# A change to a kernel

A Trainium2 kernel in Tile. Each change is traced through the code before it is run; then its result is given, and at the end why.

## The inputs

From the reference program:

~~~python
D_MODEL = 1024
BATCH = 1
SEQ = 512
DEPTH = 1
DEC_BATCH = 1
DEC_SEQ = 2048
PAST_LEN = 128
N_HEADS = 16
N_KV_HEADS = 4
HEAD_DIM = 64
ATTN_WIDTH = N_HEADS * HEAD_DIM
KV_WIDTH = N_KV_HEADS * HEAD_DIM
WINDOW = 128
BLOCK = 128
ROPE_THETA = 10000.0
POOL_WIDTH = D_MODEL
POOL_WINDOWS = (2, 4, 8, 16)
N_POOL_GROUPS = 4
POOL_GROUP = POOL_WIDTH // N_POOL_GROUPS
N_BRANCHES = 2
RMS_EPS = 1e-6
NEG_INF = -1e30
IN_WIDTH = 2 * POOL_WIDTH + 2 * ATTN_WIDTH + 2 * KV_WIDTH + N_BRANCHES * D_MODEL
kernel_name = "hybrid_pool_swa_gated_encoder"
_drawn_inputs = setup_inputs
def setup_inputs(seed: int = 0) -> dict:
    key = jax.random.key(seed)
    ks = jax.random.split(key, 12)
    f32 = jnp.float32
    nrm = lambda k, shape, s: jax.random.normal(k, shape, f32) * s
    return {
        "x_prompt": nrm(ks[0], (BATCH, SEQ, D_MODEL), 1.0),
        "x_sample": nrm(ks[1], (DEC_BATCH, DEC_SEQ, D_MODEL), 1.0),
        "norm_pre": 1.0 + nrm(ks[2], (DEPTH, D_MODEL), 0.05),
        "w_in": nrm(ks[3], (DEPTH, D_MODEL, IN_WIDTH), D_MODEL ** -0.5),
        "w_pool_group": nrm(ks[4], (DEPTH, N_POOL_GROUPS, POOL_GROUP, POOL_GROUP), POOL_GROUP ** -0.5),
        "pool_scale": 1.0 + nrm(ks[5], (DEPTH, POOL_WIDTH), 0.1),
        "w_pool_proj": nrm(ks[6], (DEPTH, POOL_WIDTH, D_MODEL), POOL_WIDTH ** -0.5),
        "attn_sink": nrm(ks[7], (DEPTH, N_HEADS), 1.0),
        "w_attn_proj": nrm(ks[8], (DEPTH, ATTN_WIDTH, D_MODEL), ATTN_WIDTH ** -0.5),
        "w_out": nrm(ks[9], (DEPTH, D_MODEL, D_MODEL), D_MODEL ** -0.5),
        "norm_post": 1.0 + nrm(ks[10], (DEPTH, D_MODEL), 0.05),
    }
def setup_inputs(seed=0):
    import zlib
    import numpy as np
    out = dict(_drawn_inputs(seed))
    spreads = {}
    factors = {'attn_sink': 8.0}
    for name, (base, spread) in spreads.items():
        noise = np.random.default_rng([zlib.crc32(name.encode()), seed]).standard_normal(out[name].shape)
        drawn = base * np.exp(spread * noise) if base else spread * noise
        out[name] = __import__('jax').numpy.asarray(drawn.astype(out[name].dtype))
    for name, factor in factors.items():
        out[name] = (out[name] * factor).astype(out[name].dtype)
    return out
~~~

## The kernel

This version passes the check below. Parts that the changes do not touch are left out, as marked.

~~~python
from contextlib import ExitStack
import numpy as np
import concourse.bass as bass
import concourse.tile as tile
from concourse import mybir
from concourse._compat import with_exitstack
F32 = mybir.dt.float32
F32R = mybir.dt.float32r
BF16 = mybir.dt.bfloat16
AF = mybir.ActivationFunctionType
ALU = mybir.AluOpType
PSUM = bass.MemoryType.PSUM
DRAM = bass.MemoryType.DRAM
D = 1024
SP, SS = 512, 2048
TOK = SP + SS
NKT = 8
TB = 512
HD = 64
NKV = 4
WIN = 128
NEG = -1e30
EPS = 1e-6
POOLW = (2, 4, 8, 16)
NPAIR = 26
BLOCKS = ((0, 768), (768, 1664), (1664, 2560))
HALF = 448
ORDER = ("M1", "M6", "M2", "M5", "M7", "M3", "M4")
WOP = {"M1": "A11", "M2": "A12", "M3": "S4", "M4": "A22", "M5": "S1", "M6": "S2", "M7": "S3"}
XOP = {"M1": "B11", "M2": "B21", "M3": "B22", "M4": "T4", "M5": "T1", "M6": "T2", "M7": "T3"}
SOPS = ("S2", "S1", "S3", "S4")
XS = ("B11", "T2", "B21", "T1", "T3", "B22", "T4")
NX = 7 * 2 * 4 * HALF
TILES = 7
S_AT, T_AT, V_AT, PERIOD = (0, 1, 3, 5), (3, 5, 8), (9, 11, 13), 12
CUTS = (28, 46, 64)
PUTS0, PUTS = (8, 14, 20, 26, 40, 44, 60, 62), (2, 5, 8, 11, 16, 20, 44, 48)
TASKS = ((62, 166), (36, 164), (36, 176))
NLATE, LATE1 = 5, 4
NW, NZ, NH, NR = 7, 6, 4, 3
@with_exitstack
def encoder(ctx, tc, a, out):
    nc = tc.nc
    V, A, G, T = nc.vector, nc.scalar, nc.gpsimd, nc.tensor
    const = ctx.enter_context(tc.tile_pool(name="const", bufs=1))
    sb = ctx.enter_context(tc.tile_pool(name="sb", bufs=1))
    ps = ctx.enter_context(tc.tile_pool(name="ps", bufs=1, space=PSUM))
    dr = ctx.enter_context(tc.tile_pool(name="dr", bufs=1, space=DRAM))
    PS = {"g": 2, "s": 3, "t": 2, "o": 1}
    def psum(tag):
        return ps.tile([128, 512], F32, tag=tag, bufs=PS[tag], name="ps_" + tag)
    def ztile(dt=F32):
        return sb.tile([128, 1024], dt, tag="z", bufs=NZ, name="z")
    def htile():
        return sb.tile([128, 512], F32, tag="h", bufs=NH, name="h")
    def utile():
        return sb.tile([128, 512], F32, tag="u", bufs=4, name="u")
    def stile():
        return sb.tile([128, 512], F32, tag="s", bufs=2, name="s")
    def rtile():
        return sb.tile([128, 1536], F32, tag="R", bufs=NR, name="R")
    def qtile(dt=F32):
        return sb.tile([128, 2048], dt, tag="Q", bufs=2, name="Q")
    def half_tile():
        return sb.tile([128, 512], F32, tag="A21", bufs=2, name="A21")
    def rope_tile():
        return sb.tile([128, 2, 896], F32, tag="rope", bufs=1, name="rope")
    def row_tile():
        return sb.tile([128, 896], F32, tag="rbc", bufs=1, name="rbc")
    def wtile():
        return sb.tile([128, 2, 512], F32R, tag="w", bufs=NW, name="w")
    def load(shape, src, tag):
        t = const.tile(shape, F32, tag=tag, name=tag)
        nc.sync.dma_start(t, src)
        return t
    def move(dst, src):
        nc.sync.dma_start(dst.bitcast(F32), src.bitcast(F32))
    def store(dst, src):
        G.dma_start(dst.bitcast(F32), src.bitcast(F32))
    def scratch(name, shape, dt=F32):
        return dr.tile(shape, dt, tag=name, bufs=1, name=name)
    def hi_lo(hi, lo, src):
        A.copy(hi, src)
        V.tensor_sub(lo, src, hi.bitcast(F32))
    arena = const.tile([128, NX], F32R, tag="arena", name="arena")
    def region(off, *shape):
        n = int(np.prod(shape))
        x = arena[:, off:off + n]
        if len(shape) == 2:
            x = x.rearrange("p (a b) -> p a b", a=shape[0])
        return x
    mhalf = const.tile([128, 8], F32, tag="mhalf", name="mhalf")
    V.memset(mhalf, -0.5)
    ones = const.tile([128, 1], F32, tag="ones", name="ones")
    V.memset(ones, 1.0)
    rcol = const.tile([128, TOK // 128], F32, tag="rcol", name="rcol")
    xrow = [scratch(f"t{s}_{k}", [128, 4 * (b - a_)]) if s else None for s, (a_, b) in enumerate(BLOCKS) for k in range(4)]
    n0 = BLOCKS[0][1]
    rawu = [scratch(f"rawu{f}", [128, n0 + 24]) for f in range(8)]
    rawg = [scratch(f"rawg{f}", [128, n0]) for f in range(8)]
    ucarry = const.tile([128, 8, 16], F32, tag="ucarry", name="ucarry")
    gcarry = const.tile([128, 8, 8], F32, tag="gcarry", name="gcarry")
    cst = {"mask": const.tile([128, 384], F32, tag="mask", name="mask")}
    wp = [scratch(f"wpool{f}", [128, 1024]) for f in range(8)]
    swd = [scratch(f"sw{p}", [128, 2048]) for p in range(NPAIR)]
    qd = [scratch(f"q{kv}", [128, 4, TOK]) for kv in range(NKV)]
    kd = scratch("k", [128, NKV, TOK])
# ... lines 108 to 114 left out
    def mm3(o, xs, ys, start, stop, more=False):
        T.matmul(o, lhsT=xs[0], rhs=ys[0], start=start, stop=False, skip_group_check=more)
        T.matmul(o, lhsT=xs[0], rhs=ys[1], start=False, stop=False, skip_group_check=more)
        T.matmul(o, lhsT=xs[1], rhs=ys[0], start=False, stop=stop, skip_group_check=more)
    class Item:
        def __init__(self, make, tiles=1):
            self.make, self.tiles, self.w = make, tiles, None
        def load(self):
            if self.w is None:
                self.w = self.make()
    def run(prog, tiles):
        order = []
        for it, f in prog:
            if it is not None and it not in order[-40:]:
                order.append(it)
        pos = {id(it): i for i, it in enumerate(order)}
        for it, f in prog:
            if it is not None:
                left = tiles
                for x in order[pos[id(it)]:]:
# ... lines 135 to 139 left out
    def fold():
        steps, fetches = [], []
        def raw_load(src, n):
            raw = (htile, utile)[n % 2 if n < 4 else 0]()
            nc.sync.dma_start(raw, src)
            return raw
        def split(raw):
            w = wtile()
            hi_lo(w[:, 0, :], w[:, 1, :], raw)
            return w
        for g in range(4):
            for half in range(2):
                hs = slice(half * 512, (half + 1) * 512)
                n, raws = 2 * g + half, []
                def fetch(g=g, hs=hs, n=n, raws=raws):
                    raws += [raw_load(x, n) for x in (a["w_pool_group"][g], a["wu_t"][2 * g, :, hs], a["wu_t"][2 * g + 1, :, hs])]
                def make(n=n, raws=raws, fetch=fetch):
                    if n < 4:
                        fetch()
                    return [split(x) for x in raws]
                fetches.append(fetch)
                it = Item(make, 3)
                st = {}
                for i in range(4):
                    def f(it=it, st=st, i=i, g=g, half=half):
# ... lines 165 to 170 left out
                        if i % 2 == 1:
# ... lines 172 to 175 left out
                            for c in range(2):
                                dst = wp[2 * g + c][:, k0 * 128:(k0 + 2) * 128].rearrange("p (r c) -> p r c", r=2)
                                store(dst, tv[:, :, c * 128:(c + 1) * 128])
                    steps.append((it, f))
        return steps, fetches
    ssqs = {}
    def first_stats(k, x):
        t0, t1 = BLOCKS[0][0] // 128, BLOCKS[0][1] // 128
        n = t1 - t0
        if k == 0:
            ssqs["a"] = row_tile()[:, 0:128 * n]
# ... lines 187 to 192 left out
        if k == 7:
# ... lines 194 to 196 left out
            ssqs[0] = sb.tile([128, 16], F32, tag="ssq", bufs=2, name="ssq")
            V.tensor_copy(ssqs[0][:, 0:n], p[:, 0:n])
    def stats_load(s, ts):
        if s not in ssqs:
            ssqs[s] = sb.tile([128, 16], F32, tag="ssq", bufs=2, name="ssq")
        res = []
        for t in ts:
            for j in range(2):
                res.append((t, j, htile()))
                nc.sync.dma_start(res[-1][2], a["x"][t * 128:(t + 1) * 128, j * 512:(j + 1) * 512])
        return res
    def stats_sum(s, xs):
        t0 = BLOCKS[s][0] // 128
        for t, j, x in xs:
            i = 8 * j + t - t0
            A.activation(x, x, AF.Square, accum_out=ssqs[s][:, i:i + 1])
    rbc = {}
    def rstd(s):
        t0, t1 = BLOCKS[s][0] // 128, BLOCKS[s][1] // 128
        n, ssq = t1 - t0, ssqs[s]
        if s > 0:
            G.tensor_add(ssq[:, 0:n], ssq[:, 0:n], ssq[:, 8:8 + n])
        G.tensor_scalar(ssq[:, 0:n], ssq[:, 0:n], 1.0 / D, EPS, op0=ALU.mult, op1=ALU.add)
        G.tensor_tensor(rcol[:, t0:t1], ssq[:, 0:n], mhalf[:, 0:n], ALU.pow)
    def prep_r(s):
        t0, t1 = BLOCKS[s][0] // 128, BLOCKS[s][1] // 128
        rbc[s] = row_tile()
        for c in range(t0, t1, 4):
            n = min(4, t1 - c)
            p = psum("t")
            for i in range(n):
                T.transpose(p[:, i * 128:(i + 1) * 128], rcol[:, c + i:c + i + 1].to_broadcast([128, 128]), cst["ident"])
            A.copy(rbc[s][:, (c - t0) * 128:(c - t0 + n) * 128], p[:, 0:n * 128])
    def normed(s, k, t):
        W = BLOCKS[s][1] - BLOCKS[s][0]
        V.scalar_tensor_tensor(t[:, 0:W], t[:, 0:W], cst["gpre"][:, k:k + 1], rbc[s][:, 0:W], ALU.mult, ALU.mult)
    def load_xt(s, k, t):
        a_, b = BLOCKS[s]
        nc.sync.dma_start(t[:, 0:b - a_], a["xt"][k, :, a_:b])
        return t
    def xop(r):
        off = XS.index(r) * 8 * HALF
        return [region(off + e * 4 * HALF, 4, HALF) for e in range(2)]
    X = {r: xop(r) for r in XS}
    def put(r, k, src):
        w = src.shape[-1]
        hi_lo(X[r][0][:, k, 0:w], X[r][1][:, k, 0:w], src)
    def first_operands():
        s = 0
        W = BLOCKS[s][1] - BLOCKS[s][0]
# ... lines 247 to 259 left out
        yield
        t1, t2 = [], []
        for k in range(4):
            normed(s, k + 4, h[k + 4])
            t1.append(utile()[:, 0:w])
            t2.append(htile()[:, 0:w])
            V.tensor_sub(t1[k], h[k][:, r], h[k][:, l])
            V.tensor_sub(t2[k], h[k + 4][:, r], t1[k])
            put("T2", k, t2[k])
        yield
# ... lines 270 to 273 left out
        for k in range(4):
            put("T1", k, t1[k])
            V.tensor_sub(h[k][:, r], h[k][:, r], h[k + 4][:, r])
        yield
# ... lines 278 to 286 left out
    PIECE = {"B11": 0, "B21": 2, "B22": 3, "T1": 4, "T2": 5, "T3": 6, "T4": 7}
    def later_load(s, k, c):
        a_, b = BLOCKS[s]
        w = (b - a_) // 2
        res = []
        for j in range(2):
            t = htile()[:, 0:w].rearrange("p (i t) -> p i t", i=2)
            nc.sync.dma_start(t, a["xt"][k + 4 * j, :, a_:b].rearrange("p (i t) -> p i t", i=2)[:, :, c * w // 2:(c + 1) * w // 2])
            res.append(t)
        return res
    def later_form(s, k, c, xs):
        x1, x2 = xs
        W = BLOCKS[s][1] - BLOCKS[s][0]
        w = W // 2
        cs = slice(c * w // 2, (c + 1) * w // 2)
        ta, tb = (htile()[:, 0:w].rearrange("p (i t) -> p i t", i=2) for _ in range(2))
        for x, i in ((x1, k), (x2, k + 4)):
            V.scalar_tensor_tensor(x, x, cst["gpre"][:, i:i + 1], rbc[s][:, 0:W].rearrange("p (i t) -> p i t", i=2)[:, :, cs], ALU.mult, ALU.mult)
        V.tensor_sub(ta[:, 0, :], x1[:, 1, :], x1[:, 0, :])
        V.tensor_sub(ta[:, 1, :], x2[:, 1, :], ta[:, 0, :])
        V.tensor_sub(tb[:, 0, :], x1[:, 1, :], x2[:, 1, :])
        V.tensor_sub(tb[:, 1, :], x2[:, 0, :], ta[:, 1, :])
        row = xrow[4 * s + k].rearrange("p (j t) -> p j t", j=8)
        store(row[:, 0, cs], x1[:, 0, :])
        for i, t in enumerate((x2, ta, tb)):
            store(row[:, 2 * i + 2:2 * i + 4, cs], t)
    pieces = {}
    def fetch_operand(s, r):
        w = (BLOCKS[s][1] - BLOCKS[s][0]) // 2
        pieces[r] = []
        for k in range(4):
            t = htile()[:, 0:w]
            nc.sync.dma_start(t, xrow[4 * s + k][:, PIECE[r] * w:(PIECE[r] + 1) * w])
            pieces[r].append(t)
    def put_operand(r):
        for k, t in enumerate(pieces.pop(r)):
            put(r, k, t)
    class Pair:
        def __init__(self, s, n, srcs):
            self.s, self.n, self.srcs = s, n, srcs
            self.R, self.S = None, {}
            self.items = {r: Item(lambda r=r: self.op(WOP[r])) for r in ORDER}
        def raw(self):
            if self.R is not None:
                return
            self.R = rtile()
            for c0, c1, src in self.srcs:
                nc.sync.dma_start(self.R[:, c0:min(c1, 1536)], src[:, 0:min(c1, 1536) - c0])
            if self.s == 0:
                self.A21 = half_tile()
                src = self.srcs[-1][2]
                nc.sync.dma_start(self.A21, src[:, src.shape[-1] - 512:])
        def sums(self):
# ... lines 340 to 342 left out
            S = self.S = {n: q[:, i * 512:(i + 1) * 512] for i, n in enumerate(SOPS)}
# ... lines 344 to 352 left out
        def op(self, n):
            self.raw()
            if n[0] == "S":
                self.sums()
            src = self.S[n] if n[0] == "S" else self.R[:, ("A11", "A12", "A22").index(n) * 512:][:, 0:512]
            w = wtile()
            hi_lo(w[:, 0, :], w[:, 1, :], src)
            return w
    def pair_steps(pair, post, slot):
        s = pair.s
        w = (BLOCKS[s][1] - BLOCKS[s][0]) // 2
        st, steps = {}, []
        tags = {"A": "g", "B": "s", "C": "o" if slot else "s"}
        def add(u, half, acc, t):
            with tc.high_priority():
                for dst, c in post.dst(u, half):
                    V.tensor_add(dst, acc[:, c], t[:, c])
            post.done(u, half)
        for r in ORDER:
            def f(r=r):
                bank = {"M1": "A", "M2": "A", "M6": "B", "M5": "B", "M3": "B", "M7": "C", "M4": "C"}[r]
                first = r in ("M1", "M6", "M7")
                if first:
                    st[bank] = psum(tags[bank])[:, 0:w]
                acc = st[bank]
                wt = pair.items[r].w
                xh, xl = X[XOP[r]]
                for k in range(4):
                    c = slice(k * 128, (k + 1) * 128)
                    mm3(acc, (wt[:, 0, c], wt[:, 1, c]), (xh[:, k, 0:w], xl[:, k, 0:w]), first and k == 0, k == 3, not first)
                if r == "M1":
                    st["s"] = stile()[:, 0:w]
                    with tc.high_priority():
                        A.copy(st["s"], acc)
                elif r == "M6":
                    st["U2"] = utile()[:, 0:w]
                    with tc.high_priority():
                        V.tensor_add(st["U2"], acc, st["s"])
                elif r == "M2":
                    post.start()
                    with tc.high_priority():
                        for dst, c in post.dst(0, 0):
                            post.first(dst, acc[:, c])
                    post.done(0, 0)
                elif r == "M5":
                    st["U4"] = utile()[:, 0:w]
                    with tc.high_priority():
                        V.tensor_add(st["U4"], acc, st["s"])
                elif r == "M7":
                    add(1, 1, acc, st["U4"])
                elif r == "M3":
                    add(0, 1, acc, st["s"])
                else:
                    add(1, 0, acc, st["U2"])
                    post.finish()
            steps.append((pair.items[r], f))
        return steps
    class Post:
        def __init__(self, s):
            self.s = s
            self.a, self.b = BLOCKS[s]
            self.W = self.b - self.a
            self.w = self.W // 2
        def start(self):
            self.z = [ztile(), ztile()]
        def dst(self, u, half):
            return [(self.z[u][:, half * self.w:(half + 1) * self.w], slice(0, self.w))]
        def first(self, dst, src):
            A.copy(dst, src)
        def done(self, u, half):
            pass
        def finish(self):
            pass
    class Gate(Post):
        def __init__(self, s, to, fs):
            super().__init__(s)
            self.to, self.fs = to, fs
        def first(self, dst, src):
            A.activation(dst, src, AF.Sigmoid)
        def done(self, u, half):
            if (u, half) != (0, 0):
                d = self.dst(u, half)[0][0]
                A.activation(d, d, AF.Sigmoid)
        def finish(self):
            for z, f in zip(self.z, self.fs):
                store(self.to[f][:, self.a:self.b], z[:, 0:self.W])
    class Silu(Post):
        def __init__(self, s, fs):
            super().__init__(s)
            self.fs = fs
        def finish(self):
            g = ztile()[:, 0:self.W]
            for z, f in zip(self.z, self.fs):
                z = z[:, 0:self.W]
                A.activation(g, z, AF.Sigmoid)
                V.tensor_mul(z, z, g)
                store(sld[f][:, self.a:self.b], z)
    rope = {}
    def load_rope(s, n):
        a_, b = BLOCKS[s]
        t = rope_tile()
        nc.sync.dma_start(t[:, :, 0:b - a_], a[n][:, :, a_:b])
        rope[0] = t
    class Rope(Post):
        def __init__(self, s, to):
            super().__init__(s)
            self.to = to
        def finish(self):
            W = self.W
            x1, x2 = (z[:, 0:W] for z in self.z)
            cs, sn = rope[0][:, 0, 0:W], rope[0][:, 1, 0:W]
            t1, t2 = ztile()[:, 0:W], ztile()[:, 0:W]
            V.tensor_mul(t1, x1, cs)
            V.tensor_mul(t2, x2, sn)
            V.tensor_sub(t1, t1, t2)
            V.tensor_mul(x2, x2, cs)
            V.tensor_mul(x1, x1, sn)
            V.tensor_add(x2, x2, x1)
            for c, (y, spare) in enumerate(((t1, t2), (x2, x1))):
                hi, lo = spare.bitcast(F32R), y.bitcast(F32R)
                hi_lo(hi, lo, y)
                for e, z in enumerate((hi, lo)):
                    rows = slice((2 * e + c) * 32, (2 * e + c + 1) * 32)
                    for h in range(4):
                        store(self.to[rows, h, self.a:self.b], z[32 * h:32 * h + 32, :])
    class Values(Post):
        def tr_steps(self):
            steps = []
            n = self.W // 128
            for c in range(0, n, 2):
                def f(c=c):
                    m = min(2, n - c)
                    p = psum("t")
                    for i in range(m):
                        for u in range(2):
                            T.transpose(p[:, i * 256 + u * 128:i * 256 + (u + 1) * 128], self.z[u][:, (c + i) * 128:(c + i + 1) * 128], cst["ident"])
                    src = p.rearrange("p (i h d) -> p i h d", i=2, h=4)
                    for i in range(m):
                        vt = htile().bitcast(F32R).rearrange("p (h d) -> p h d", h=4)
                        hi_lo(vt[:, :, 0:64], vt[:, :, 64:128], src[:, i, :, :])
                        store(vd[:, :, self.a // 128 + c + i, :], vt)
                steps.append(f)
            return steps
    class Pool(Post):
        def __init__(self, s, f):
            super().__init__(s)
            self.f = f
            self.last = self.b == TOK
        def start(self):
            super().start()
            u = self.z[0]
            if self.s == 0:
                V.memset(u[:, 0:16], 0.0)
                V.memset(u[:, 16 + SP:24 + SP], 0.0)
            else:
                V.tensor_copy(u[:, 0:16], ucarry[:, self.f, :])
                V.tensor_copy(self.z[1][:, 0:8], gcarry[:, self.f, :])
            self.n = 16 + self.W + (8 if self.s == 0 or self.last else 0)
            if self.last:
                V.memset(u[:, 16 + self.W:24 + self.W], 0.0)
        def dst(self, u, half):
            t0 = half * self.w
            if u == 1:
                return [(self.z[1][:, 8 + t0:8 + t0 + self.w], slice(0, self.w))]
            cuts = [t0, t0 + self.w]
            if self.s == 0 and t0 < SP < t0 + self.w:
                cuts.insert(1, SP)
            return [(self.z[0][:, c + 16 + (8 if self.s == 0 and c >= SP else 0):][:, 0:d - c], slice(c - t0, d - t0)) for c, d in zip(cuts, cuts[1:])]
        def finish(self):
            f, s, W, n = self.f, self.s, self.W, self.n
            u, g = self.z
            V.tensor_copy(ucarry[:, f, :], u[:, 16 + W + (8 if s == 0 else 0) - 16:16 + W + (8 if s == 0 else 0)])
            if s > 0 or f >= NLATE:
                self.silu()
                V.tensor_copy(gcarry[:, f, :], g[:, W:W + 8])
                self.pool()
                return
            sg = sb.tile([128, 8], F32, tag="sg", bufs=2, name="sg")
# ... lines 531 to 534 left out
        def silu(self):
            f, W, g = self.f, self.W, self.z[1]
            self.t = [ztile()]
            sg = self.t[0][:, 0:W]
            z = g[:, 8:8 + W]
            A.activation(sg, z, AF.Sigmoid)
            V.scalar_tensor_tensor(z, z, cst["pscale"][:, f:f + 1], sg, ALU.mult, ALU.mult)
        def pool(self):
            f, s, W, n = self.f, self.s, self.W, self.n
            u, g = self.z
            m = n - 16
            edges = [(8, 0), (SP, 1), (SP + 16, 0)] if s == 0 else [(m - 8, 1)] if self.last else []
            x = pool_mean(f // 2, u, m, self.t, ztile, edges)
            for xo, go, c, t in [(8, 8, SP, 0), (SP + 16, SP + 8, W - SP - 8, SP)] if s == 0 else [(0, 0, m, self.a - 8)]:
                V.tensor_mul(x[:, xo:xo + c], x[:, xo:xo + c], g[:, go:go + c])
                store(pbd[f][:, t:t + c], x[:, xo:xo + c])
    def pool_mean(k, u, m, tmp, more, edges):
        w = POOLW[k]
        x, c0, st = u, 8 - w // 2, 1
        while st < w:
            c = m + w - 2 * st
            if len(tmp) < 2 and st > 1:
                tmp.append(more())
            d = tmp[0] if x is not tmp[0] else tmp[1]
            V.tensor_add(d[:, 0:c], x[:, c0:c0 + c], x[:, c0 + st:c0 + st + c])
            x, c0, st = d, 0, 2 * st
        for o, e in edges:
            G.tensor_mul(x[:, o:o + 8], x[:, o:o + 8], cst["edge"][:, k, e, :])
            G.tensor_scalar(x[:, o:o + 8], x[:, o:o + 8], float(w), None, op0=ALU.mult)
        V.scalar_tensor_tensor(x[:, 0:m], x[:, 0:m], 1.0 / w, u[:, 8:8 + m], ALU.mult, ALU.subtract)
        return x
    LATE = (
# ... lines 567 to 569 left out
    def late_load(f, j):
        m0, m1, g0, g1 = LATE[j][:4]
        u, g = htile(), htile()
        nc.sync.dma_start(u[:, 0:m1 - m0 + 16], rawu[f][:, m0:m1 + 16])
        nc.sync.dma_start(g[:, 0:g1 - g0], rawg[f][:, g0:g1])
        return u, g
    def late_pool(f, j, ug):
        u, g = ug
        m0, m1, g0, g1, edges, parts = LATE[j]
        tmp = [htile()]
        z, sg = g[:, 0:g1 - g0], tmp[0][:, 0:g1 - g0]
        A.activation(sg, z, AF.Sigmoid)
        V.scalar_tensor_tensor(z, z, cst["pscale"][:, f:f + 1], sg, ALU.mult, ALU.mult)
        x = pool_mean(f // 2, u, m1 - m0, tmp, htile, edges)
        for xo, go, c, t in parts:
            V.tensor_mul(x[:, xo:xo + c], x[:, xo:xo + c], g[:, go:go + c])
            store(pbd[f][:, t:t + c], x[:, xo:xo + c])
    def phase1():
        prog = []
        fs, fold_raws = fold()
        fold0 = [fs[4 * k][0] for k in range(4)]
        forming = first_operands()
        xs0 = {}
        n0 = BLOCKS[0][1] // 128
        def first():
            cst["ident"] = load([128, 128], a["ident"], "ident")
            cst["gpre"] = load([128, NKT], a["norm_pre"], "gpre")
            next(forming)
            for k in range(4):
                fold0[k].load()
            pairs[0].raw()
            pairs[1].raw()
            next(forming)
            rstd(0)
        def second():
            prep_r(0)
            next(forming)
        def third():
            next(forming)
        def consts():
            cst["pscale"] = load([128, NKT], a["pool_scale"], "pscale")
            cst["edge"] = load([128, 4, 2, 8], a["edge"], "edge")
        def src(i):
            return [(0, 2048, a["w_h"][i])]
        def psrc(f):
            return [(0, 1024, wp[f]), (1024, 2048, a["w_pg"][f])]
        pairs, posts = [], []
        for s in range(len(BLOCKS)):
            specs = [(0, src(0), Rope(s, kd)), (1, src(1), Values(s))]
            for kv in range(NKV):
                g = {
                    "q": (2 + kv, src(2 + kv), Rope(s, qd[kv])),
                    "ag": (6 + kv, src(6 + kv), Silu(s, (2 * kv, 2 * kv + 1))),
                    "ga": (10 + kv, src(10 + kv), Gate(s, gad, (2 * kv, 2 * kv + 1))),
                    "gp": (14 + kv, src(14 + kv), Gate(s, gpd, (2 * kv, 2 * kv + 1))),
                }
                for j in range(2):
                    g[f"u{j}"] = (18 + 2 * kv + j, psrc(2 * kv + j), Pool(s, 2 * kv + j))
                specs += [g[x] for x in (("q", "ag", "u0", "gp", "u1", "ga") if kv < 3 else ("q", "u0", "ag", "u1", "gp", "ga"))]
            pairs += [Pair(s, n, sr) for n, sr, _ in specs]
            posts += [x for _, _, x in specs]
        def fetch_weights(upto):
            for x in pairs[:upto + 1]:
                x.raw()
            for x in pairs[:upto]:
                if x.s > 0:
                    x.sums()
        def form_next():
            next(forming)
        hooks = {}
        def hook(s, i, j, f):
            hooks.setdefault((s, i, j), []).append(f)
        tasks = [[], [], []]
        def task(s, load, form):
            box = {}
            tasks[s].append((lambda: box.update(x=load()), lambda: form(box["x"])))
        for s in range(len(BLOCKS)):
            hook(s, 1, 6, lambda s=s: load_rope(s, "rope_q"))
            for (i, j), f in zip(((2, 2), (2, 4), (3, 0), (3, 3)), posts[NPAIR * s + 1].tr_steps()):
                hook(s, i, j, f)
            if s + 1 == len(BLOCKS):
                continue
            t0, t1 = BLOCKS[s + 1][0] // 128, BLOCKS[s + 1][1] // 128
            for t in range(t0, t1, 2):
                ts = range(t, min(t + 2, t1))
                def stats(x, s=s, last=t + 2 >= t1):
                    stats_sum(s + 1, x)
                    if last:
                        rstd(s + 1)
                task(s, lambda s=s, ts=ts: stats_load(s + 1, ts), stats)
            for k in range(4):
                for c in range(2):
                    def form(x, s=s, k=k, c=c):
                        if k + c == 0:
                            prep_r(s + 1)
                        later_form(s + 1, k, c, x)
                    task(s, lambda s=s, k=k, c=c: later_load(s + 1, k, c), form)
            hook(s, NPAIR - 3, 6, lambda s=s: fetch_operand(s + 1, XOP[ORDER[0]]))
            for j, r in enumerate(ORDER):
                hook(s, NPAIR - 1, j, lambda r=r: put_operand(XOP[r]))
                if j < 6:
                    hook(s, NPAIR - 1, j, lambda s=s, r=ORDER[j + 1]: fetch_operand(s + 1, XOP[r]))
        for i in range(2 * NLATE):
            f, j = i // 2, i % 2
            task(1 if i < LATE1 else 2, lambda f=f, j=j: late_load(f, j), lambda x, f=f, j=j: late_pool(f, j, x))
        ap_keys = [k for k in swp if k[0] == "w_ap"]
        for u in range(0, 16, 2):
            task(2, lambda u=u: [split_load(k) for k in ap_keys[u:u + 2]], lambda x: [split_form(*y) for y in x])
        hook(0, 3, 0, lambda: nc.sync.dma_start(cst["mask"], a["mask"]))
        last = NPAIR - 1
        for k in range(4):
            hook(2, last - 1, 0, lambda k=k: pre["load"](k))
        for j, i in ((2, 0), (4, 1), (6, 2)):
            hook(2, last, j, lambda i=i: early_raws(i))
        for j, ks in ((3, (0, 1)), (4, (2, 3)), (5, (4, 5)), (6, (6, 7))):
            for k in ks:
                hook(2, last, j, lambda k=k: pre["form"](k))
                if k < 4:
                    hook(2, last, j, lambda k=k: pre["load"](k + 4))
        for j in range(5):
            hook(0, 1, j, form_next)
        hook(0, 1, 6, consts)
        prog.append((None, first))
        prog += fs[0:2]
        prog.append((None, second))
        prog += fs[2:16]
        prog.append((None, third))
        for s in range(len(BLOCKS)):
            prog.append((None, lambda s=s: load_rope(s, "rope_k")))
            seq = []
            for i in range(NPAIR):
                edge = i < 2 or i >= NPAIR - 2
                steps = pair_steps(pairs[NPAIR * s + i], posts[NPAIR * s + i], i % 2)
                for j in range(7):
                    seq.append((2 * j + (i % 2 if i < 2 else 7 * i if not edge else 14 * NPAIR + i % 2), i, j, steps[j]))
            t0, t1 = TASKS[s]
            n = len(tasks[s])
            for k, (begin, form) in enumerate(tasks[s]):
                t = t0 + (t1 - t0) * k / n
                seq.append((t, None, 0, begin))
                seq.append((t + 0.6 * (t1 - t0) / n, None, 0, form))
            for _, i, j, x in sorted(seq, key=lambda v: v[0]):
                if i is None:
                    prog.append((None, x))
                    continue
                prog.append(x)
                if j == 0 and i not in (0, NPAIR - 2):
                    last = NPAIR * s + i + (1 if i in (1, NPAIR - 1) else 2)
                    prog.append((None, lambda last=last: fetch_weights(last)))
                prog += [(None, f) for f in hooks.get((s, i, j), [])]
                if s == 0 and j == 2 and i in (4, 5, 6, 7):
                    prog += fs[4 * i:4 * i + 4]
                if s == 0 and j == 3 and i in (3, 4, 5, 6):
                    prog.append((None, fold_raws[i + 1]))
        return prog
    def split_load(key):
        h = htile()
        n, u, j = key
        nc.sync.dma_start(h, a[n][u, j] if n == "w_out" else a[n][u, :, j * 512:(j + 1) * 512])
        return h, swp[key]
    pre = {"raws": {}}
    def early_raws(i):
        t, n, k = (rtile(), 3, 3 * i) if i < 3 else (qtile(), 4 if i == 3 else 3, 4 * i - 3)
        for j in range(n):
            u, half = divmod(k + j, 2)
            r = t[:, j * 512:(j + 1) * 512]
            nc.sync.dma_start(r, a["w_pp"][u, :, half * 512:(half + 1) * 512])
            pre["raws"]["w_pp", u, half] = r
    def split_form(h, dst):
        t = htile()
        hi, lo = t.bitcast(F32R), h.bitcast(F32R)
        hi_lo(hi, lo, h)
        for e, x in enumerate((hi, lo)):
            store(dst[:, e, :], x)
    SETS = [(region(o, 8, 512), region(o + 4096, 8, 512)) for o in (8192, 0)]
    QT = [region(16384 + i * 2048, 4, 512) for i in range(2)]
    KT = [[region(20480 + i * 1536 + e * 768, 768) for e in range(2)] for i in range(2)]
    VT = [region(23552 + i * 768, 6, 128) for i in range(2)]
    def phase2():
        def constants():
            cst["sink"] = load([128, 16], a["attn_sink"].partition_broadcast(128), "sink")
            cst["nsink"] = const.tile([128, 16], F32, tag="nsink", name="nsink")
            V.tensor_scalar(cst["nsink"], cst["sink"], -1.0, None, op0=ALU.mult)
            cst["gpost"] = [half_tile() for _ in range(2)]
            for j in range(2):
                nc.sync.dma_start(cst["gpost"][j], a["norm_post"][j * 512:(j + 1) * 512].partition_broadcast(128))
        abd = [[scratch(f"ab{n}_{f}", [128, TB]) for f in range(8)] for n in range(5)]
        m1d = [[scratch(f"m1{n}_{f}", [128, TB]) for f in range(8)] for n in range(5)]
        blocks = [("prompt", SP, 0, 0)] + [("sample", SS, t, SP + t) for t in range(0, SS, TB)]
        fresh = {k for k in swp if k[0] != "w_ap"}
        def weights(key):
            w = wtile()
            if key in fresh:
                fresh.remove(key)
                h, dst = (pre["raws"].pop(key), swp[key]) if key in pre["raws"] else split_load(key)
                hi_lo(w[:, 0, :], w[:, 1, :], h)
                store(dst, w)
            else:
                move(w, swp[key])
            return w
        def unit(name, u, post, mov, pre):
            st, steps = {}, []
            for half in range(2):
                it = Item(lambda half=half: weights((name, u, half)))
                for i in range(4):
                    def f(it=it, i=i, k=half * 4 + i):
                        if k == 0:
                            st["p"] = psum("g")
                            pre()
                        c = slice(i * 128, (i + 1) * 128)
                        mm3(st["p"], (it.w[:, 0, c], it.w[:, 1, c]), (mov[0][:, k, :], mov[1][:, k, :]), k == 0, k == NKT - 1)
                        if k == NKT - 1:
                            post(st["p"])
                    steps.append((it, f))
            return steps
        def fetch(src, g0):
            t = utile()
            nc.sync.dma_start(t, src[:, g0:g0 + TB])
            return t
        def put_set(n, k, src):
            t = htile()
            nc.sync.dma_start(t, src)
            hi_lo(SETS[n][0][:, k, :], SETS[n][1][:, k, :], t)
        first_puts = {}
        def first_load(k):
            first_puts[k] = htile()
            nc.sync.dma_start(first_puts[k], pbd[k][:, 0:TB])
        def first_form(k):
            hi_lo(SETS[1][0][:, k, :], SETS[1][1][:, k, :], first_puts.pop(k))
        pre.update(load=first_load, form=first_form)
        def puts(st, srcs):
            return [lambda k=k: put_set(st, k, srcs(k)) for k in range(NKT)]
        def at(steps, extra, where=None):
            where = where or [len(steps) * i // len(extra) for i in range(len(extra))]
            res = []
            for i, x in enumerate(steps):
                res += [(None, f) for f, j in zip(extra, where) if j == i]
                res.append(x)
            return res
        def pp_puts(n, st):
            return puts(st, lambda k: pbd[k][:, blocks[n][3]:blocks[n][3] + TB])
        def ap_puts(n, st):
            return puts(st, lambda k: abd[n][k])
        def pp(n, st):
            g0 = blocks[n][3]
            steps = []
            for f in range(8):
                x = {}
                def pre(f=f, x=x):
                    x["g"] = fetch(gpd[f], g0)
                def post(p, f=f, x=x):
                    V.tensor_mul(x["g"], x["g"], p)
                    store(m1d[n][f], x["g"])
                steps += unit("w_pp", f, post, SETS[st], pre)
            return steps
        def ap(n, st, mt):
            g0 = blocks[n][3]
            steps = []
            for f in range(8):
                x = {}
                def pre(f=f, x=x):
                    x["g"], x["m"] = fetch(gad[f], g0), fetch(m1d[n][f], 0)
                def post(p, f=f, x=x):
                    V.tensor_mul(x["g"], x["g"], p)
                    V.tensor_add(x["g"], x["g"], x["m"])
                    hi_lo(SETS[mt][0][:, f, :], SETS[mt][1][:, f, :], x["g"])
                steps += unit("w_ap", f, post, SETS[st], pre)
            return steps
        def out_phase(n, mt, tail):
            seq, S, T0, g0 = blocks[n]
            y = out[seq]
            og = {}
            def evac(half, t, acc):
                i = 2 * t + half
                if not og:
                    og["so"] = sb.tile([128, 8], F32, tag="so", bufs=2, name="so")
# ... lines 846 to 854 left out
                with tc.high_priority():
                    A.activation(o, acc, AF.Square, accum_out=so[:, i:i + 1])
                    V.tensor_mul(o, acc, cst["gpost"][half])
                ss = og.get(("ss", t))
                if half == 0:
                    og[t] = o
                    ss = og["ss", t] = sb.tile([128, 4], F32, tag="ss", bufs=8, name="ss")
# ... lines 862 to 866 left out
                G.tensor_tensor(ss[:, 2:3], ss[:, 1:2], mhalf[:, 0:1], ALU.pow)
                for j, z in enumerate((og[t], o)):
                    c = slice(j * 512, (j + 1) * 512)
                    V.scalar_tensor_tensor(xs[:, c], z, ss[:, 2:3], xs[:, c], ALU.mult, ALU.add)
                    if tail and t == 3:
                        store(y[rows, c], xs[:, c])
                if not (tail and t == 3):
                    store(y[rows, :], xs)
            steps, accs = [], {}
            late_w = {}
            for half in range(2):
                late = half == 1 and tail
                def make(u, half=half, late=late):
                    key = "w_out", half, u
                    if not late:
                        return weights(key)
                    w = SETS[1 - mt]
                    for e in range(2):
                        move(w[e][:, u, :], swp[key][:, e, :])
                    return w
                items = [Item(lambda u=u, make=make: make(u)) for u in range(NKT)]
                lead = 0 if late else NKT - 2
                order = [(u, t) for u in range(lead) for t in range(4)] + [(u, t) for t in range(4) for u in range(lead, NKT)]
                for u, t in order:
                    def f(it=items[u], u=u, t=t, half=half, late=late):
                        if half == 1 and u == 2 and t % 2 == 0:
                            q = qtile()
                            for j in range(2):
# ... lines 895 to 901 left out
                        if u == NKT - 1:
                            evac(half, t, accs[t])
                    steps.append((items[u], f))
            return steps
        kvt = {}
        def fetch_kv(n, kv):
            seq, S, T0, g0 = blocks[n]
            first, last = T0 == 0, T0 + TB == S
            lo, hi = (g0 if first else g0 - 128), (g0 + TB if last else g0 + TB + 128)
            c = hi - lo
            i = (4 * n + kv) % 2
# ... lines 913 to 923 left out
        def attn_group(n, kv, b):
            seq, S, T0, g0 = blocks[n]
            first, last = T0 == 0, T0 + TB == S
            kb0 = 1 if first and b == 0 else 0
            kb1 = 2 if last and b == 3 else 3
            nk = (kb1 - kb0) * 128
            base = 0 if first else 1
# ... lines 931 to 934 left out
            def scores(h):
                def f():
                    st = kvt[n, kv]
                    mask, sink, nsink = cst["mask"], cst["sink"], cst["nsink"]
                    if h == 0:
                        x["P"] = rtile()
                        for k in ("nm", "l", "e"):
                            x[k] = sb.tile([128, 4], F32, tag=k, bufs=3, name=k)
# ... lines 943 to 946 left out
                    H = 4 * kv + h
# ... lines 948 to 951 left out
                    P = x["P"][:, h * 384:(h + 1) * 384]
                    A.activation(P[:, 0:nk], s, AF.Exp, bias=nm[:, h:h + 1], scale=-1.0, accum_out=l[:, h:h + 1])
                    pr.append(P)
                    if h == 3:
                        G.tensor_add(e, nm, sink[:, 4 * kv:4 * kv + 4])
# ... lines 957 to 965 left out
                    if h == 3:
                        if b == 1 and kv < 3:
                            fetch_kv(n, kv + 1)
                        elif b == 1 and n + 1 < len(blocks):
                            fetch_kv(n + 1, 0)
                return f
            def trans(i):
                def f():
                    tp = psum("t")
                    for h in range(4):
                        T.transpose(tp[:, h * 128:(h + 1) * 128], pr[h][:, i * 128:(i + 1) * 128], cst["ident"])
                    if i % 2 == 0:
                        x["pt"] = qtile(F32R).rearrange("p (i e t) -> p i e t", i=2, e=2)
                    pts[i] = x["pt"][:, i % 2]
                    with tc.high_priority():
                        hi_lo(pts[i][:, 0, :], pts[i][:, 1, :], tp)
                return f
# ... lines 983 to 1009 left out
        def grid(groups):
            slots = [None] * (PERIOD * (len(groups) + 2))
            def put(i, f):
                while slots[i] is not None:
                    i += 1
                slots[i] = f
            for n, (s, t, v) in enumerate(groups):
                for i in range(4):
                    put(PERIOD * n + S_AT[i], s[i])
                for i in range(len(t)):
                    put(PERIOD * (n + 1) + T_AT[i], t[i])
                    put(PERIOD * (n + 1) + V_AT[i], v[i])
            return slots
        def mix(steps, slots):
            res, n, done = [], len(slots), 0
            for i, s in enumerate(slots):
                if s is not None:
                    res.append((None, s))
                upto = len(steps) * (i + 1) // n
                res += steps[done:upto]
                done = upto
            return res
        slots = grid([attn_group(n, kv, b) for n in range(5) for kv in range(NKV) for b in range(4)])
        cuts = [0] + [PERIOD * g + 2 for g in CUTS] + [len(slots)]
        prog = [(None, lambda: early_raws(3)), (None, constants), (None, lambda: early_raws(4))]
        for n in range(4):
            x, y = n % 2, 1 - n % 2
            if n == 0:
                first = pp(0, 1)
                prog += first[:8] + [(None, lambda: fetch_kv(0, 0))] + first[8:24]
                fill = at(first[24:], pp_puts(1, 0)) + at(pp(1, 0), ap_puts(0, 1), PUTS0) + ap(0, 1, 0)
            else:
                fill = at(pp(n + 1, x), ap_puts(n, y), PUTS) + ap(n, y, x)
            if n > 0:
                prog += fill[:10]
                fill = fill[10:]
            prog += mix(fill, slots[cuts[n]:cuts[n + 1]])
            prog += at(out_phase(n, x, False), pp_puts(n + 2, y) if n < 3 else ap_puts(4, y))
        prog += ap(4, 0, 1)
        prog += out_phase(4, 1, True)
        return prog
    with tc.manual_schedule(engines={T.engine}):
        run(phase1() + phase2(), TILES)
def _tables():
# ... lines 1054 to 1057 left out
    sc = np.float32(HD ** -0.5)
    rope_k = np.stack([np.concatenate([c.T] * 4, axis=0), np.concatenate([s.T] * 4, axis=0)], axis=1)
    rope_q = rope_k * sc
    rel = np.arange(128)[:, None] - (np.arange(384)[None, :] - WIN)
    mask = np.where(np.abs(rel) <= WIN, 0.0, NEG).astype(np.float32)
    edge = np.zeros((4, 2, 8), np.float32)
    for g, w in enumerate(POOLW):
        for i in range(8):
            edge[g, 0, i] = np.float32(1.0) / np.float32(min(i, w // 2) + w // 2)
            edge[g, 1, i] = np.float32(1.0) / np.float32(w // 2 + min(w // 2, 8 - i))
    edge = np.broadcast_to(edge, (128, 4, 2, 8))
    return {"rope_k": rope_k, "rope_q": rope_q, "mask": mask, "edge": edge, "ident": np.eye(128, dtype=np.float32)}
def _units(w):
    n = w.shape[1] // 128
    return np.ascontiguousarray(w.reshape(NKT, 128, n, 128).transpose(2, 1, 0, 3)).reshape(n, 128, 1024)
def _pair(x, y):
    return np.concatenate([x, y[:, 512:], y[:, :512]], axis=1)
def kernel(**inputs):
# ... lines 1076 to 1107 left out
    aps = {k: nc.dram_tensor("in_" + k, v.shape, mybir.dt.from_np(v.dtype), kind="ExternalInput").ap() for k, v in arrays.items()}
    outs = {
        "prompt": nc.dram_tensor("out_prompt", (SP, D), F32, kind="ExternalOutput").ap(),
        "sample": nc.dram_tensor("out_sample", (SS, D), F32, kind="ExternalOutput").ap(),
# ... lines 1112 to 1117 left out
~~~

## The check

Each version is built for the chip and then run in the instruction-level simulator with its race detector on. The run must end, and the outputs must be finite and agree with the reference within bounds. A version can fail by a data race, a semaphore race, a deadlock, NaN or inf, wrong values, a read of memory that it has not written, or a refusal by the build. The simulator fills memory that was never written with NaN and refuses most reads of bytes that still belong to an earlier tile. Tile gives a tile its slot at its first write; tiles of one tag take their slots in the order in which the code first writes them, while other ready work may be reordered; a deadlock over slots is found when the kernel is built.

## Change 1, to the kernel above

~~~diff
--- before.py
+++ after.py
@@ -645,7 +645,7 @@
             tasks[s].append((lambda: box.update(x=load()), lambda: form(box["x"])))
         for s in range(len(BLOCKS)):
             hook(s, 1, 6, lambda s=s: load_rope(s, "rope_q"))
-            for (i, j), f in zip(((2, 2), (2, 4), (3, 0), (3, 3)), posts[NPAIR * s + 1].tr_steps()):
+            for (i, j), f in zip(((3, 0), (3, 2), (3, 4), (4, 1)) if s else ((2, 2), (2, 4), (3, 0), (3, 3)), posts[NPAIR * s + 1].tr_steps()):
                 hook(s, i, j, f)
             if s + 1 == len(BLOCKS):
                 continue
@@ -664,11 +664,6 @@
                             prep_r(s + 1)
                         later_form(s + 1, k, c, x)
                     task(s, lambda s=s, k=k, c=c: later_load(s + 1, k, c), form)
-            hook(s, NPAIR - 3, 6, lambda s=s: fetch_operand(s + 1, XOP[ORDER[0]]))
-            for j, r in enumerate(ORDER):
-                hook(s, NPAIR - 1, j, lambda r=r: put_operand(XOP[r]))
-                if j < 6:
-                    hook(s, NPAIR - 1, j, lambda s=s, r=ORDER[j + 1]: fetch_operand(s + 1, XOP[r]))
         for i in range(2 * NLATE):
             f, j = i // 2, i % 2
             task(1 if i < LATE1 else 2, lambda f=f, j=j: late_load(f, j), lambda x, f=f, j=j: late_pool(f, j, x))
@@ -694,33 +689,43 @@
         prog.append((None, second))
         prog += fs[2:16]
         prog.append((None, third))
+        seq = []
+        def when(s, i, j):
+            return 7 * (NPAIR * s + i) + 2 * j if NPAIR * s + i > 1 else 2 * j + i
         for s in range(len(BLOCKS)):
-            prog.append((None, lambda s=s: load_rope(s, "rope_k")))
-            seq = []
+            begin = when(s, 0, 0)
+            seq.append((begin - 0.5, None, None, 0, lambda s=s: load_rope(s, "rope_k")))
             for i in range(NPAIR):
-                edge = i < 2 or i >= NPAIR - 2
                 steps = pair_steps(pairs[NPAIR * s + i], posts[NPAIR * s + i], i % 2)
                 for j in range(7):
-                    seq.append((2 * j + (i % 2 if i < 2 else 7 * i if not edge else 14 * NPAIR + i % 2), i, j, steps[j]))
+                    seq.append((when(s, i, j), s, i, j, steps[j]))
             t0, t1 = TASKS[s]
             n = len(tasks[s])
-            for k, (begin, form) in enumerate(tasks[s]):
-                t = t0 + (t1 - t0) * k / n
-                seq.append((t, None, 0, begin))
-                seq.append((t + 0.6 * (t1 - t0) / n, None, 0, form))
-            for _, i, j, x in sorted(seq, key=lambda v: v[0]):
-                if i is None:
-                    prog.append((None, x))
-                    continue
-                prog.append(x)
-                if j == 0 and i not in (0, NPAIR - 2):
-                    last = NPAIR * s + i + (1 if i in (1, NPAIR - 1) else 2)
-                    prog.append((None, lambda last=last: fetch_weights(last)))
-                prog += [(None, f) for f in hooks.get((s, i, j), [])]
-                if s == 0 and j == 2 and i in (4, 5, 6, 7):
-                    prog += fs[4 * i:4 * i + 4]
-                if s == 0 and j == 3 and i in (3, 4, 5, 6):
-                    prog.append((None, fold_raws[i + 1]))
+            for k, (load_, form) in enumerate(tasks[s]):
+                t = begin + t0 + (t1 - t0) * k / n
+                seq.append((t, None, None, 0, load_))
+                seq.append((t + 0.6 * (t1 - t0) / n, None, None, 0, form))
+            if s + 1 < len(BLOCKS):
+                seq.append((when(s, NPAIR - 3, 6) + 0.1, None, None, 0, lambda s=s: fetch_operand(s + 1, XOP[ORDER[0]])))
+                for j, r in enumerate(ORDER):
+                    t = when(s, NPAIR - 1, j) + 3.1
+                    seq.append((t, None, None, 0, lambda r=r: put_operand(XOP[r])))
+                    if j < 6:
+                        seq.append((t, None, None, 0, lambda s=s, r=ORDER[j + 1]: fetch_operand(s + 1, XOP[r])))
+        for _, s, i, j, x in sorted(seq, key=lambda v: v[0]):
+            if i is None:
+                prog.append((None, x))
+                continue
+            prog.append(x)
+            at = NPAIR * s + i
+            if j == 0 and at > 0:
+                last = at + (1 if at == 1 else 2)
+                prog.append((None, lambda last=last: fetch_weights(last)))
+            prog += [(None, f) for f in hooks.get((s, i, j), [])]
+            if s == 0 and j == 2 and i in (4, 5, 6, 7):
+                prog += fs[4 * i:4 * i + 4]
+            if s == 0 and j == 3 and i in (3, 4, 5, 6):
+                prog.append((None, fold_raws[i + 1]))
         return prog
     def split_load(key):
         h = htile()
~~~

### Trace

1. The hunks, in order:
   - Hunk 1: for s > 0 the Values transposes move to hooks (3,0), (3,2), (3,4), (4,1). This touches tags z, t (PSUM) and h.
   - Hunk 2: the operand fetch and put hooks are removed.
   - Hunk 3: all three blocks go into one `seq` ordered by `when`, so pairs overlap across block borders and the last two pairs run staggered by 7. The `rope_k` loads, fetches and puts become timed entries, and the task times now count from `begin`. `fetch_weights` now also runs at local i = 0 and 24. Touched are arena X and the tags h, z, s, u, R, Q, rope, w and PSUM g/s/o.

2. Times. `when(0,0,j)` = 2j and `when(0,1,j)` = 2j+1; otherwise it is 7N+2j with N = 26s+i. Block 0 up to i = 23 keeps its old times. Pair 24 runs 168..180, pair 25 175..187, pair 26 (block 1, i = 0) 182..194, pair 27 189..201. Two steps tie only if 2(j-j') is 7 or 14, which cannot occur. Block begins are 0, 182, 364. The lambdas bind s, r and `last` by default arguments, so reusing `s` in the sorted loop changes none of them, and the local `at` is separate from the function in `phase2`.

3. Is an X operand overwritten while an old pair still reads it, or read before its put? The put for r = ORDER[j] is at 175+2j+3.1.
   - j = 0: B11 is read by pair 24 at 168 and by pair 25 at 175, put at 178.1, read by pair 26 at 182.
   - j = 3: T1 is read by 25 at 181, put at 184.1, read by 26 at 188.
   - j = 6: T4 is read by 25 at 187, put at 190.1, read by 26 at 194.
   
   Each put lies between the last old read and the first new read in code order, and the dependencies on the arena follow that order. At block 1 to 2 every number shifts by 182. This closes.

4. Are the pieces ready? The first fetch is at `when(s,23,6)+0.1` = 173.1 for s = 0 and 355.1 for s = 1. The last `later_form` of block 0 comes at 157.3+5.2 = 162.5. In block 1 there are 4+8+4 = 16 tasks; the last load is at 182+36+131.25 = 349.25 and its form at 354.5, before 355.1. So the four h slots are not wanted by a fetch while a form still needs more. At each put time the put entry is appended before the next fetch, and the sort is stable: four tiles are read, then four are replaced. No new-block h user appears until the transposes at 203.

5. Rope, one buffer. `rope_k` for block 1 loads at 181.5; the last block 0 use is the finish of pair 20 at 152. It is used at 194, and `rope_q` loads at the hook (1,1,6) = 201. The first query finish is pair 28, at 196+12 = 208. Right tables at each use.

6. Values in block 1: its z is complete at 201. W = 896 gives 7 chunks, hence four steps, at 203, 207, 211 and 212. All come after 201. The old (2,2) would be at 200, so the move is needed. In block 0 Values completes at 13 and the hooks remain at 18 and later.

7. Does z (6 slots) form a cycle there? First writes run: p26 z at 186 and 190, p27's first z at 193, p26 t1/t2 at 194, p27's second z at 197, p28 z at 200 and 204, p29's first z at 207, p28 t1/t2 at 208, p29's second z at 211. Pair 26's four are released by its stores, giving slots to p28 and p29. With p27 and p28 holding two each and p29 one, p28's t1 takes the sixth slot, and its t2, with p29's second z behind it, waits for the transposes ending at 212. TensorE from 208 to 212 needs, besides the o bank of p29's M7 at 211, released by p27's M4 add:
   - a g bank for p30, released by p28's first evacuation;
   - an s bank for p30's M6 at 212, released by p28's M3 add;
   - PSUM t, freed by the V/A splits into h.
   
   None needs p28's t1/t2. It is a delay, not a cycle.

8. PSUM, s and u tags at the border: the slot parity is i % 2 and NPAIR is even, so pair 25 takes "o" for bank C and pair 26 takes "s", as in the steady pattern. The M1 copy in `s` lives j = 0..5, about 10 units, so two buffers suffice at spacing 7.

9. R and Q. At N = 24 `fetch_weights(26)` raws pair 26, which takes 23's slot, so R holds 24, 25, 26 in three slots; at N = 25 pair 27 takes 24's. `self.A21` is made only for s == 0, so pair 26 takes none. The sums of pair 26 come at 175 and need pair 24's Q. Its last reader is the S4 split for M3 at 178, about four items ahead, inside a lookahead of `TILES` = 7. Part of `run` and `sums` is left out; block 1's steady sums have the same spacing. At N = 76, `pairs[:79]` just clips.

10. End of block 2: `pre["load"](0..3)` hang on (2,24,0). That pair was formerly at relative 364, after all tasks; now it is at 364+168 = 532. Tasks there: 6 late + 8 split = 14. The last loads at 364+36+130 = 530 and forms at 536. Can h, with four slots, deadlock? The first-write order is h0, h1 (530), f0..f3 (532), t0, t1 in `split_form` (536), f4.. (545). Slots: h0, h1, f0, f1. f2 waits. h0 is released only after `hi_lo(hi, lo, h)` writes t0, which stands behind f2 and f3. Following the other holders: `first_form(0)` and `(1)` at (2,25,3) read f0 and f1 and write only SETS[1], taking no h tile.

11. Can those forms run without t0? SETS[1] is arena 0..8192, holding B11, T2 and part of B21, whose last reads are pair 77's M1, M6, M2 at 539, 541, 543. Those matmuls take weights from R and Q, not from h. The f0 data are late-pool stores to `pbd[0]`, formed before 460. So f0 and f1 are released, f2 and f3 load, forms 2 and 3 at j = 4 release them, t0 and t1 get slots, and the h tiles are released. f4 onward follow. There is no cycle, provided ready work passes a blocked first write, which the stated slot rules allow. It costs some delay.

12. Early raws at 543, 547 and 551 take the R slots freed by pairs 75 to 77: three in total. `gcarry` and `ucarry`: block 0 pool f = 7 finishes at 173, well before block 1 pools start. New operands or memory spaces: none.

13. Weighing. No overwrite or early read appears, and allocations keep their sizes. The riskiest place is the h tag at 530..547, where the prefetch moved ahead of the last split. It closes on `first_form`, which drains f0..f3 with no h tile of its own. The remaining risk is a slot cycle in the unseen parts of `sums` and `run`. The forecast is a pass.

Verdict before the run: it passes the check (chance of passing: 77 in 100).

### Result

The version passed the check. It also gave the right result on a Trainium2 chip.

## Why change 1 passed

A near version deadlocked:

~~~text
DeadlockException: Deadlock detected!
Tile A21_684 (needed by I-685, InstDMACopy from kernel.py::338) is waiting for a slot of tag 'A21' (without tag= or offset=, a tile's tag is its name) of pool 'sb' (bufs=2); all of that tag's slots are held by A21_386, A21_680.
Tile rope_1222 (needed by I-1223, InstDMACopy from kernel.py::454) is waiting for a slot of tag 'rope' (without tag= or offset=, a tile's tag is its name) of pool 'sb' (bufs=1); all of that tag's slots are held by rope_626.
[cut]
~~~

From that version to this one:

~~~diff
--- before.py
+++ after.py
@@ -646,5 +646,5 @@
         for s in range(len(BLOCKS)):
             hook(s, 1, 6, lambda s=s: load_rope(s, "rope_q"))
-            for (i, j), f in zip(((2, 2), (2, 4), (3, 0), (3, 3)), posts[NPAIR * s + 1].tr_steps()):
+            for (i, j), f in zip(((3, 0), (3, 2), (3, 4), (4, 1)) if s else ((2, 2), (2, 4), (3, 0), (3, 3)), posts[NPAIR * s + 1].tr_steps()):
                 hook(s, i, j, f)
             if s + 1 == len(BLOCKS):
@@ -692,5 +692,5 @@
         seq = []
         def when(s, i, j):
-            return 7 * (NPAIR * s + i) + 2 * j if s + i > 1 or i > 1 else 2 * j + i
+            return 7 * (NPAIR * s + i) + 2 * j if NPAIR * s + i > 1 else 2 * j + i
         for s in range(len(BLOCKS)):
             begin = when(s, 0, 0)
~~~

The joined order holds only if each block starts after the one before it. `when` fixes that start, and `begin = when(s, 0, 0)` carries it to the `rope_k` load and the tasks. With `NPAIR * s + i > 1`, only pairs 0 and 1 take `2 * j + i`; block 1 begins at 182 and block 2 at 364. The near test, `s + i > 1 or i > 1`, is also false for s = 1, i = 0. Pair 26 then sits at 0 to 12 among the steps of pairs 0 and 1, and block 1's rope load sits at -0.5.

At time 0 pair 26 calls `fetch_weights(28)`, which asks for the raws of pairs 2 to 28 and the sums of pairs 26 and 27. `A21` has two buffers, `R` three and `Q` two, while pairs 0 and 1 have barely begun. The message shows the first of these tags: `A21_684` waits while `A21_386` and `A21_680` hold the tag, likely a block 0 raw waiting for an earlier pair's sums. `rope_1222` waits behind `rope_626`; which load each is stays likely, since the list is cut. The deciding rule, from the message and the stated slot rules, is that a tile needing a slot waits until a holder is released, and a cycle of such waits ends the build. No program existed, so the near version's chip behaviour is not run; this version was right on the chip.

The trace in hindsight. The forecast was right. Step 2 decided it, with block begins 0, 182 and 364; the near version loses the middle one, putting block 1 at 0, and keeps the other two. Step 4 is false in block 1's task times: "the last load is at 182+36+131.25 = 349.25 and its form at 354.5". `TASKS[1]` is (36, 164), so 16 tasks lie 8 apart: the last load is at 338 and its form at 342.8, still before 355.1. The result settles the doubts over slot cycles in steps 7, 10 and 11. Step 9 rested partly on the left-out lines of `run` and `sums`; the completed build shows no slot cycle there.

To carry over. When per-block schedules are merged into one sorted sequence with a special case for the first entries, evaluate the time function at the first entry of every block, and check that where a block's prefetch lands among an earlier block's steps with few-buffer tags, the holders of those slots can be released without waiting for it.
